# A change to a kernel

A Trainium2 kernel in Tile. Each change is traced through the code before it is run; then its result is given, and at the end why.

## The inputs

From the reference program:

~~~python
D_MODEL = 1024
BATCH = 1
SEQ = 256
DEPTH = 2
N_A_LAYERS = DEPTH // 2
N_B_LAYERS = DEPTH - N_A_LAYERS
A_HEADS = 8
A_HEAD_DIM = 128
A_WIDTH = A_HEADS * A_HEAD_DIM
A_CONV = 4
A_CHUNK = 64
B_HEADS = 16
B_GROUPS = 2
B_HPG = B_HEADS // B_GROUPS
B_HEAD_DIM = 64
B_WIDTH = B_HEADS * B_HEAD_DIM
N_BRANCH = 3
L_CMP = 32
CMP_STRIDE = 16
CMP_HIDDEN = 256
L_SLC = 64
N_SEL = 16
WINDOW = 512
Q_BLOCK = 64
NUM_BUCKETS = 32
MAX_DISTANCE = 128
EPS = 1e-6
NEG_INF = -1e30
SEL_BOOST = 1e9
CHUNK = 64
N_MIXERS = 2
N_SB_LAYERS = (DEPTH + 1) // 2
N_RG_LAYERS = DEPTH // 2
SB_HEADS = 16
SB_HEAD_DIM = D_MODEL // SB_HEADS
Q_BLOCK_2 = 128
RG_WIDTH = D_MODEL
RG_BLOCKS = 16
RG_BLOCK_DIM = RG_WIDTH // RG_BLOCKS
RG_CONV = 4
RG_C = 8.0
D_FF = 4 * D_MODEL
_drawn_inputs = setup_inputs
def setup_inputs(seed=0):
    out = dict(first_inputs(seed))
    for name, value in second_inputs(seed + 1).items():
        if name != "x":
            out[name + "_2"] = value
    return out
def setup_inputs(seed=0):
    import zlib
    import numpy as np
    out = dict(_drawn_inputs(seed))
    spreads = {}
    factors = {'rel_bias': 4.528,
     'ada_b': 2.994,
     'norm_g': 6.985,
     'a_onorm_g': 8.0,
     'kv_norm_g': 8.0,
     'cmp_pos_k': 8.0,
     'cmp_pos_v': 8.0,
     'cmp_k_w1': 4.197,
     'cmp_k_w2': 4.169,
     'norm_mix_2': 5.027,
     'norm_mlp_2': 3.659,
     'rg_conv_b_2': 5.342,
     'rg_b_a_2': 64.0,
     'rg_b_x_2': 49.05,
     'norm_final_2': 7.561}
    for name, (base, spread) in spreads.items():
        noise = np.random.default_rng([zlib.crc32(name.encode()), seed]).standard_normal(out[name].shape)
        drawn = base * np.exp(spread * noise) if base else spread * noise
        out[name] = __import__('jax').numpy.asarray(drawn.astype(out[name].dtype))
    for name, factor in factors.items():
        out[name] = (out[name] * factor).astype(out[name].dtype)
    return out
~~~

## The kernel

This version passes the check below. Parts that the changes do not touch are left out, as marked.

~~~python
import math
from contextlib import ExitStack
import numpy as np
import concourse.bass as bass
import concourse.tile as tile
from concourse import mybir
from concourse._compat import with_exitstack
F32 = mybir.dt.float32
F32R = mybir.dt.float32r
AF = mybir.ActivationFunctionType
OP = mybir.AluOpType
PSUM = bass.MemoryType.PSUM
DRAM = bass.MemoryType.DRAM
P = 128
T = 256
NB = 8
D = 1024
BIG = 1e30
EPS = 1e-6
NC = 15
_V = {}
def _vec_layout():
    at = 0
    for name, n in [
        ("ada_b0", 24), ("ada_b1", 24), ("norm_g0", 8), ("norm_g1", 8), ("kv_g", 8), ("final_g", 8),
        ("mix0", 8), ("mix1", 8), ("mlp0", 8), ("mlp1", 8), ("norm_final", 8), ("aconv", 96), ("rconv", 32),
        ("rconv_b", 8), ("rb_a", 8), ("rb_x", 8), ("lam", 8), ("onorm", 1), ("pos_k", 16), ("pos_v", 16),
        ("dt", 1), ("alog", 1),
    ]:
        _V[name] = (at, n)
        at += n
    return at
NV = _vec_layout()
_C = {}
def _const_layout():
    at = 0
    for name, n in [
        ("ident", 128), ("dmask", 128), ("lvl", 512), ("lv0", 32), ("bd32", 128), ("idp", 32), ("sel127", 128),
        ("flip", 128), ("rowmask", 1), ("sbmask", 384), ("lrev", 128),
    ]:
        _C[name] = (at, n)
        at += n
    return at
NCST = _const_layout()
def _consts():
    c = np.zeros((P, NCST), np.float32)
    def put(name, a):
        at, n = _C[name]
        c[:, at:at + n] = np.asarray(a, np.float32).reshape(P, n)
# ... lines 50 to 71 left out
def _bias_consts():
# ... lines 73 to 79 left out
    for k in range(384):
        if d[k] >= 0:
            c[b[k], k] = 1.0
        else:
            c[32:, k] = BIG
    return c
@with_exitstack
def block_kernel(ctx, tc, I, out, stop=None):
    nc = tc.nc
    pe, act, dve, pool, sync = nc.tensor, nc.scalar, nc.vector, nc.gpsimd, nc.sync
    cst = ctx.enter_context(tc.tile_pool(name="cst", bufs=1))
    wp = ctx.enter_context(tc.tile_pool(name="wp", bufs=4))
    xp = ctx.enter_context(tc.tile_pool(name="xp", bufs=2))
    sp = ctx.enter_context(tc.tile_pool(name="sp", bufs=2))
    psm = ctx.enter_context(tc.tile_pool(name="psm", bufs=2, space=PSUM))
    psd = ctx.enter_context(tc.tile_pool(name="psd", bufs=6, space=PSUM))
    dram = ctx.enter_context(tc.tile_pool(name="dram", bufs=1, space=DRAM))
    vec = cst.tile([P, NV], F32, name="vec")
    sync.dma_start(vec, I["vecs"])
    cc = cst.tile([P, NCST - 512], F32, name="cc")
    ones = cst.tile([P, P], F32, name="ones")
    pool.memset(ones, 1.0)
    def V(name, i=None):
        at, n = _V[name]
        return vec[:, at:at + n] if i is None else vec[:, at + i:at + i + 1]
    def C(name, a=0, n=None):
        at, m = _C[name]
        return cc[:, at + a:at + (m if n is None else a + n)]
    ident = C("ident")
    def bank():
        return psd.tile([P, 512], F32, name="bk")
    def load(name, u, p=None):
        raw = p.tile([P, D], F32, name="raw") if p else wp.tile([P, D], F32, name="raw", bufs=6)
        sync.dma_start(raw, I[name][u])
        return raw
    def split_w(raw_u, eng=None, p=wp):
        b = 4
        H = p.tile([P, 1024], F32R, name="wH", bufs=b)
        L = p.tile([P, 1024], F32R, name="wL", bufs=b)
        act.activation(H, raw_u, AF.Copy)
        (eng or dve).tensor_tensor(L, raw_u, H, OP.subtract)
        return H, L
    def units(name, us, on_pool=lambda u: False, ahead=1, raw=(), first=()):
        yield from first[:-ahead]
        q = list(first[-ahead:])
        for i, u in enumerate(us):
            q.append(split_w(raw[i] if i < len(raw) else load(name, u), pool if on_pool(u) else dve))
            if len(q) > ahead:
                yield q.pop(0)
        yield from q
    PE_ORDER = {mybir.EngineType.PE}
    early = []
    def ahead_of(name=None, us=()):
        if name:
            early.append([split_w(load(name, u), pool, wx) for u in us])
    clock = [0.0]
    queue = []
    def start(gen, wait=0.0):
        queue.append([clock[0] + wait, gen])
    def later(wait, cost, fn):
        def gen():
            fn()
            yield cost, None
        start(gen(), wait)
    def spend(cost):
        clock[0] += cost
        while queue:
            e = min(queue, key=lambda e: e[0])
            if e[0] > clock[0]:
                break
            cost, wait = next(e[1], (0.0, None))
            clock[0] += cost
            if wait is None:
                queue.remove(e)
            else:
                e[0] = clock[0] + wait
    def drain():
        while queue:
            spend(0.1)
    def proj(ps, W, X):
        for k in range(NB):
            proj_k(ps, W, X, k)
            spend(0.327)
    def proj_many(pss, Ws, X):
        for k in range(NB):
            for ps, W in zip(pss, Ws):
                proj_k(ps, W, X, k)
    def proj_k(ps, W, X, k, fresh=True, last=True):
        h, l = [w[:, k * P:(k + 1) * P] for w in W]
        xH, xL = X[0][k], X[1][k]
        pe.matmul(ps, h, xH, start=fresh and k == 0, stop=False)
        pe.matmul(ps, h, xL, start=False, stop=False)
        pe.matmul(ps, l, xH, start=False, stop=last and k == NB - 1)
    def split_x(x, k, g=None, tag="x"):
        H = xp.tile([P, T], F32R, name=f"{tag}H{k}")
        L = xp.tile([P, T], F32R, name=f"{tag}L{k}")
        if g is None:
            act.activation(H, x, AF.Copy)
            dve.tensor_tensor(L, x, H, OP.subtract)
        else:
            act.activation(H, x, AF.Copy, scale=g)
            dve.scalar_tensor_tensor(L, x, g, H, OP.mult, OP.subtract)
        return H, L
    def split_all(xs, g=None, tag="x"):
        r = [split_x(x, k, None if g is None else g(k), tag) for k, x in enumerate(xs)]
        return [a for a, _ in r], [b for _, b in r]
    def add_split(X, x, k, g=None):
        for a, b in zip(X, split_x(x, k, g)):
            a.append(b)
    def proj_t(ps, Ws, X, t, nk, n, u0=0, pin=False):
        for u, (H, L) in enumerate(Ws):
            for i in range(nk):
                k = (u0 + u) * nk + i
                h, l = H[:, i * n:(i + 1) * n], L[:, i * n:(i + 1) * n]
                s = slice(t * P, (t + 1) * P)
                first = pe.matmul(ps, X[0][k][:, s], h, start=(k == 0), stop=False)
                if pin and u + i == 0:
                    tc.keep_in_program_order(first)
                pe.matmul(ps, X[1][k][:, s], h, start=False, stop=False)
                pe.matmul(ps, X[0][k][:, s], l, start=False, stop=(k == NB - 1))
    class OutProj:
        def __init__(self, name, n=NB, on_pool=lambda u: False):
            self.u, self.n, self.k = units(name, range(n), on_pool), n, 0
            self.acc = None
        def step(self, y):
            if self.acc is None:
                self.acc = [p.tile([P, 512], F32, name=m).rearrange("p (a t) -> p a t", a=2)
                            for p, m in ((psm, "mm"), (psm, "mm"), (psd, "bk"), (psd, "bk"))]
            H, L = next(self.u)
            yH, yL = y
            end = self.k == self.n - 1
            for n in range(NB):
                o = self.acc[n // 2][:, n % 2, :]
                s = slice(n * P, (n + 1) * P)
                pe.matmul(o, H[:, s], yH, start=self.k == 0 and n % 2 == 0, stop=False)
                pe.matmul(o, H[:, s], yL, start=False, stop=False)
                pe.matmul(o, L[:, s], yH, start=False, stop=end and n % 2 == 1)
                spend(0.327)
            self.k += 1
        def out(self, n):
            return self.acc[n // 2][:, n % 2, :]
    def rsqrt(y, x, tag):
        n = int(np.prod(x.shape[1:]))
        t = sp.tile([P, 2, 16], F32, name=tag + "n")
        hx, t = t[:x.shape[0], 0, :n], t[:x.shape[0], 1, :n]
        if len(x.shape) == 3:
            hx, t = [v.rearrange("p (a b) -> p a b", a=x.shape[1]) for v in (hx, t)]
        i32 = mybir.dt.int32
# ... lines 228 to 230 left out
        for _ in range(3):
            if n <= 2:
# ... lines 233 to 235 left out
                for i in range(n):
                    c = slice(i, i + 1)
                    dve.scalar_tensor_tensor(y[:, c], t[:, c], 1.5, y[:, c], OP.add, OP.mult)
            else:
                dve.tensor_tensor(t, y, y, OP.mult)
                dve.tensor_tensor(t, t, hx, OP.mult)
                dve.scalar_tensor_tensor(y, t, 1.5, y, OP.add, OP.mult)
    def row_of(ps, col):
        return pe.transpose(ps, col.to_broadcast([P, P]), ident)
    class Stats:
        def __init__(self, n=1):
            self.ps = bank()[:, 0:2 * n].rearrange("p (t n) -> p t n", t=2)
            self.acc = []
        def square(self, x, k, g=1.0):
            s = xp.tile([P, T], F32, name=f"h{k}", bufs=1)
            act.activation(s, x, AF.Square, scale=g)
            if k:
                pool.tensor_tensor(self.acc[-1], self.acc[-1], s, OP.add)
            else:
                self.acc.append(s)
        def squares(self, xs, g=None):
            for k, x in enumerate(xs):
                self.square(x, k, g(k) if g else 1.0)
        def add(self, x, k):
            s = xp.tile([P, T], F32, name=f"h{k}", bufs=1)
            act.activation(s, x, AF.Square)
            for t in range(2):
                pe.matmul(self.ps[:, t, :], s[:, t * P:(t + 1) * P], ones[:, 0:1], start=k == 0 and t == 0, stop=k == NB - 1 and t == 1)
        def sums(self):
            for i, sq in enumerate(self.acc):
                for t in range(2):
                    pe.matmul(self.ps[:, t, i:i + 1], sq[:, t * P:(t + 1) * P], ones[:, 0:1], start=True, stop=True)
        def rstd_cols(self, tag):
            ms = sp.tile([P, 2], F32, name="ms")
            dve.tensor_scalar(ms, self.ps[:, :, 0], 1.0 / D, EPS, OP.mult, OP.add)
            rc = sp.tile([P, 2], F32, name=tag + "c")
            rsqrt(rc, ms, "ms")
            return rc
        def rstd(self, tag):
            rc = self.rstd_cols(tag)
            return rows_of(rc, tag), rc
    def rows_of(rc, tag):
        ps = psd.tile([P, T], F32, name="bk")
        for t in range(2):
            tc.keep_in_program_order(row_of(ps[:, t * P:(t + 1) * P], rc[:, t:t + 1]))
        r = sp.tile([P, T], F32, name=tag)
        act.activation(r, ps, AF.Copy)
        return r
    def lockstep(lanes, n=1):
        for _ in range(n):
            for l in list(lanes):
                if next(l, 1) == 1:
                    lanes.remove(l)
    def finish(xs):
        for k in range(NB):
            sync.dma_start(out[:, k, :], xs[k])
    def table(name):
        tc.keep_in_program_order(act.preload_act_table_set(name))
    table("natural_log_exp_and_others")
    crow = wp.tile([P, D], F32, name="raw", bufs=6)
    sync.dma_start(crow, I["c"].partition_broadcast(P))
    sil = cst.tile([P, D], F32, name="sil")
# ... lines 298 to 300 left out
    mods = [cst.tile([P, 24], F32, name=f"mod{l}") for l in range(2)]
    def ada(l, u, p=None):
        raw = load("ada", 24 * l + u, p)
        dve.tensor_tensor_reduce(out=raw, in0=raw, in1=sil, scale=1.0, scalar=V(f"ada_b{l}", u), op0=OP.mult, op1=OP.add,
                                 accum_out=mods[l][:, u:u + 1])
    def scale_(l, k):
        return mods[l][:, 2 * k:2 * k + 1]
    def shift_(l, k):
        return mods[l][:, 2 * k + 1:2 * k + 2]
    def gate_(l, k):
        return mods[l][:, 16 + k:17 + k]
    with ExitStack() as ph:
        ph.enter_context(tc.manual_schedule(engines={mybir.EngineType.PE, mybir.EngineType.SP}))
        dp = ph.enter_context(tc.tile_pool(name="dp", bufs=1))
        gs = dp.tile([P, NB], F32, name="gs")
        gb = dp.tile([P, NB], F32, name="gb")
        wba = dp.tile([P, NB, 64], F32, name="wba")
        with tc.tile_pool(name="ap", bufs=7) as ap:
            sync.dma_start(cc[:, 0:P], I["consts"][:, 0:P])
            x = []
            xa = xp.tile([P, NB, T], F32, name="r", bufs=1)
# ... lines 322 to 326 left out
            X = [], []
            for k in range(NB):
# ... lines 329 to 338 left out
                if k in (1, 2, 3):
                    for i in range(2):
                        u = len(w0)
                        w0.append(split_w(load("a_in", u), pool if i else dve, ap if u > 1 else wp))
                hk = xp.tile([P, T], F32, name=f"h{k}", bufs=1)
                pool.tensor_tensor(hk, x[k], rs, OP.mult)
                dve.scalar_tensor_tensor(gs[:, k:k + 1], scale_(0, k), 1.0, V("norm_g0", k), OP.add, OP.mult)
                act.activation(hk, hk, AF.Identity, bias=shift_(0, k), scale=gs[:, k:k + 1])
                add_split(X, hk, k)
                h.append(hk)
                if k == 3:
                    sync.dma_start(wba, I["w_ba"])
                for j in range(4) if k == 3 else [k] if k > 3 else []:
                    for i in range(6):
                        proj_k(ps0[i], w0[i], X, j, fresh=i % 2 == 0, last=i % 2 == 1)
                    pe.matmul(ba, wba[:, j, :], h[j], start=(j == 0), stop=(j == NB - 1))
            sync.dma_start(cc[:, P:], I["consts"][:, P:NCST - 512])
        order = list(range(24, 26)) + list(range(6, 24)) + list(range(26, 32))
        wu = units("a_in", order, on_pool=lambda u: True, raw=[load("a_in", u) for u in order[:6]])
        dq = ph.enter_context(tc.tile_pool(name="dq", bufs=2))
        coef = dp.tile([64, 1], F32, name="coef")
        lg = dp.tile([64, T], F32, name="lg")
        t1 = dp.tile([64, T], F32, name="lgt")
# ... lines 362 to 375 left out
        gcd = dram.tile([8, T], F32, name="gcd")
        sync.dma_start(gcd, lg[ar, :])
        E = dp.tile([P, 8, 2, P], F32, name="E")
        sync.dma_start(E, bass.AP(tensor=gcd[:].tensor, offset=gcd[:].offset, ap=[[0, P], [T, 8], [1, T]]))
        cb = dp.tile([P, 2, 64], F32, name="cb")
        gc = cb[:, :, 32:40]
        ngc = dp.tile([P, 2, 8], F32, name="ngc")
        eg = dp.tile([P, 8], F32, name="eg")
        egl = dp.tile([P, 8], F32, name="egl")
        fac = dp.tile([P, 2, 4, 2, 2], F32, name="fac")
        beta = dp.tile([P, 2, 8], F32, name="beta")
        pool.memset(fac, 128.0 ** -0.5)
        def decay():
            pcb = psd.tile([P, 2, 64], F32, name="bk")
# ... lines 390 to 398 left out
            pgl = psd.tile([P, 8], F32, name="bk")
# ... lines 400 to 404 left out
        awc = dp.tile([P, 96], F32, name="awc")
        dve.tensor_scalar(awc, V("aconv"), 0.5, None, OP.mult)
        ong = dp.tile([P, 1], F32, name="ong")
        dve.tensor_scalar(ong, V("onorm"), 0.5, None, OP.mult)
        qkv = {}
        oh = dp.tile([P, 4, 4], F32, name="oh")
        pool.memset(oh, 0.0)
        for i in range(4):
            pool.memset(oh[:, i, i:i + 1], 1.0)
        prow = {}
        def qkv_block(pr, i):
# ... lines 416 to 418 left out
            else:
                ps = psm.tile([P, T], F32, name="mm")
                proj(ps, next(wu), X)
            y = dq.tile([P, T], F32, name="cv", bufs=3)
            w = [awc[:, b + 24 * t:b + 24 * t + 1] for t in range(4)]
# ... lines 424 to 426 left out
            f = dq.tile([P, T], F32, name=f"qkv{i}", bufs=4 if i in (2, 3) else 2)
# ... lines 428 to 431 left out
            if i < 4:
                sq = dq.tile([P, T], F32, name="sq", bufs=3)
                act.activation(sq, f, AF.Square)
                def sums():
                    if i == 0:
                        prow[pr] = bank()
                    pe.matmul(prow[pr][0:4, 0:T], oh[:, i], sq, start=i == 0, stop=i == 3)
                    if i == 3:
                        start(prepare(pr, pr % 2), 0.5)
                later(4.5 if pr else 8.0, 0.43, sums)
        lv = C("lvl").rearrange("p (n b t) -> p n b t", n=4, b=4)
        bd32 = C("bd32").rearrange("p (b t) -> p b t", b=4)
        idp = C("idp")
        hc = [(h2, c) for h2 in range(2) for c in range(2)]
        def prepare(pr, lane):
# ... lines 447 to 449 left out
            col = dq.tile([P, 4, 2, 4], F32, name=f"col{lane}")
            rr, rf, xs = col[:, 0], col[:, 1], col[:, 2]
            nr = dq.tile([P, T], F32, name="sq", bufs=3)[0:4]
# ... lines 453 to 463 left out
            with tc.issue_after(last.ins):
                for d in hd:
                    pool.tensor_tensor(E[:, d], E[:, d], dm, OP.add)
                    for c in range(2):
                        act.activation(E[:, d, c], E[:, d, c], AF.Exp, bias=ngc[:, c, d:d + 1])
            yield 0.1, 3.5
            ma = dq.tile([P, 2, 2, 2, P], F32, name=f"ma{lane}")
            kq = dq.tile([P, 2, 2, 2, P], F32, name="kq", bufs=1)
# ... lines 472 to 481 left out
            rv = dq.tile([P, 2, 3, P], F32, name=f"rv{lane}")
# ... lines 483 to 498 left out
            q1 = dq.tile([P, 2, P], F32, name=f"q1{lane}")
# ... lines 500 to 503 left out
        def four(a):
            return a.unsqueeze(1).to_broadcast([P, 4, 32])
        def delta(pr, lane):
# ... lines 507 to 509 left out
            mb = dq.tile([P, 4, P], F32, name=f"mb{lane}", bufs=1)
            dve.tensor_tensor(mb, ma[:, :, :, 0, :].rearrange("p h c t -> p (h c) t"),
                              C("bd32").unsqueeze(1).to_broadcast([P, 4, P]), OP.mult)
            uc = dq.tile([P, 2, 4, 32], F32, name=f"qs{lane}", bufs=1)
# ... lines 514 to 520 left out
            for n in range(1, 5):
# ... lines 522 to 524 left out
                z = dq.tile([P, 4, 4, 32], F32, name=f"z{lane}", bufs=1)
# ... lines 526 to 535 left out
            pz = bank()[:, 0:P].rearrange("p (n t) -> p n t", n=4)
            for i, (h2, c) in enumerate(hc):
                for e, o in zip(ev, od):
                    pe.matmul(pz[o, i], ma[e, h2, c, 0, o], uc[e, 1, i], start=True, stop=True)
            z = dq.tile([P, 4, 64], F32, name=f"vn0{lane}", bufs=1)[:, :, 0:32]
            for o in od:
                act.activation(z[o], pz[o], AF.Copy)
            u = dq.tile([P, 4, P], F32, name=f"mb{lane}", bufs=1)
            ti = dq.tile([P, 4, 64], F32, name=f"S{lane}", bufs=1)[0:64]
# ... lines 545 to 558 left out
            pw = bank()[:, 0:T].rearrange("p (n t) -> p n t", n=4)
            for i, (h2, c) in enumerate(hc):
                pe.matmul(pw[64:128, i], ma[0:64, h2, c, 0, 64:128], ti[:, i], start=True, stop=True)
            w = dq.tile([P, 4, 64], F32, name=f"qs{lane}", bufs=1)
# ... lines 563 to 571 left out
            vn0 = dq.tile([P, 2, P], F32, name=f"vn0{lane}", bufs=1)
# ... lines 573 to 577 left out
            S = dq.tile([P, 2, P], F32, name=f"S{lane}", bufs=1)
# ... lines 579 to 585 left out
            r1 = dq.tile([P, 2, P], F32, name=f"z{lane}", bufs=1)
# ... lines 587 to 592 left out
            qs = dq.tile([P, 2, P], F32, name=f"qs{lane}", bufs=1)
# ... lines 594 to 599 left out
            vn1 = dq.tile([P, 2, P], F32, name=f"S{lane}", bufs=1)
# ... lines 601 to 607 left out
            o = dq.tile([P, 2, 3, P], F32, name=f"rv{lane}")[:, :, 0:2]
            ss = dq.tile([P, 2, 2, 2], F32, name=f"ss{lane}")
            act.activation(o[:, 0], po[:, 0], AF.Copy)
            dve.tensor_tensor(o[:, 1], po[:, 1], qs, OP.add)
            for c in range(2):
                for h2 in range(2):
                    act.activation(sp.tile([P, T], F32, name="sq")[:, 0:P], o[:, c, h2, :], AF.Square, accum_out=ss[:, 0, c, h2:h2 + 1])
# ... lines 615 to 626 left out
            oT = dq.tile([P, 2, T], F32, name=f"ma{lane}")
# ... lines 628 to 631 left out
        def z_block(hd):
            ps = psm.tile([P, T], F32, name="mm")
            proj(ps, next(wu), X)
            e = xp.tile([P, T], F32, name=f"h{hd}", bufs=1)
            act.activation(e, ps, AF.Tanh, scale=0.5)
            dve.scalar_tensor_tensor(e, e, 1.0, ps, OP.add, OP.mult)
            return e
        sz = []
        for pr in range(4):
            for i in range(6):
                qkv_block(pr, i)
                if pr == 0 and i < 2:
                    sz.append(z_block(i))
            if pr < 2:
                start(delta(pr, pr % 2))
        ys = []
        op = OutProj("a_out", on_pool=lambda u: True)
        def y_split():
            hd = len(ys)
            if hd < len(sz) and o_all[hd // 2] is not None:
                y = dq.tile([P, T], F32, name="cv", bufs=3)
                dve.tensor_tensor(y, o_all[hd // 2][:, hd % 2, :], sz[hd], OP.mult)
                ys.append(split_x(y, hd, ong))
        for hd in range(2, 8):
            sz.append(z_block(hd))
            y_split()
        for hd in range(8):
            while len(ys) <= hd:
                spend(0.1)
                y_split()
# ... lines 662 to 669 left out
        S = [], []
# ... lines 671 to 676 left out
    with ExitStack() as ph:
        np_ = ph.enter_context(tc.tile_pool(name="np", bufs=1))
        cs = ExitStack()
        cp = cs.enter_context(tc.tile_pool(name="cp", bufs=1))
        bc = cp.tile([48, 384], F32, name="bc")
        sync.dma_start(bc[0:32], I["bias_c"][0:32])
        rbm = cp.tile([16, 384], F32, name="rbm")
        sync.dma_start(rbm, I["bias_c"][32:48])
        rb = cp.tile([32, 16], F32, name="rb")
# ... lines 686 to 689 left out
        bd = dram.tile([16, 384], F32, name="bd")
        sync.dma_start(bd, rbm)
        Bn = np_.tile([P, 16, T], F32, name="Bn")
        for a in range(0, 16, 4):
            src = bd[a:a + 4, :]
            sync.dma_start(Bn[:, a:a + 4, :], bass.AP(tensor=src.tensor, offset=src.offset,
                                                      ap=[[1, P], [384, 4], [1, T]]))
        ku = units("kv_b", range(4), on_pool=lambda u: True)
        kps = [bank()[:, 0:T] for _ in range(4)]
        for i in (0, 2):
            proj_many(kps[i:i + 2], [next(ku), next(ku)], S)
            if i == 0:
                st.sums()
# ... lines 703 to 706 left out
        VV = np_.tile([P, 2, T], F32, name="VV")
        vu = list(units("kv_v", range(2), on_pool=lambda u: True))
        vps = [psm.tile([P, T], F32, name="mm") for _ in range(2)]
        rs, rc = st.rstd("rs")
        for t in range(2):
            proj_t(vps[t], vu, S, t, 4, T, pin=True)
        gs = np_.tile([P, NB], F32, name="gs")
        h = []
        X = [], []
        for k in range(NB):
            hk = xp.tile([P, T], F32, name=f"h{k}", bufs=1)
# ... lines 718 to 720 left out
            add_split(X, hk, k)
            h.append(hk)
        for t in range(2):
            act.activation(VV[:, t, :], vps[t], AF.Copy, scale=rc[:, t:t + 1])
        KK = cp.tile([P, 2, T], F32, name="KK")
# ... lines 726 to 728 left out
        def stack_k(x, name):
            H = [np_.tile(list(x.shape), F32R, name=f"{name}{g}") for g in range(2)]
            L = np_.tile(list(x.shape), F32R, name=f"{name}L")
            for g in range(2):
                act.activation(H[g][half[g]], x[half[g]], AF.Copy)
                act.activation(H[g][half[1 - g]], x[half[g]], AF.Copy)
                dve.tensor_tensor(L[half[g]], x[half[g]], H[g][half[g]], OP.subtract)
            return H, L
        def score(ps, q, g, k):
            pe.matmul(ps, q, k[0], start=True, stop=False)
            pe.matmul(ps, q[half[g]], k[1], start=False, stop=True)
        KH, KL = stack_k(KK, "KK")
        tk = [cp.tile([P, 2, T], F32, name=f"tk{i}") for i in range(2)]
        for i in range(2):
            for g in range(2):
                r = slice(64 * g, 64 * g + 64)
                dve.tensor_tensor(tk[i][0:64, g, :], kps[i][r], rs[r], OP.mult)
                dve.tensor_tensor(tk[i][64:128, g, 0:T - 1], kps[i][r, 1:], rs[r, 1:], OP.mult)
        kc = cp.tile([P, 16], F32, name="kc")
        pool.memset(kc, 0.0)
        vc = np_.tile([16, P], F32, name="vc")
        w2 = np_.tile([P, 2, 2, 64], F32, name="w2")
        sync.dma_start(w2, I["cmp_w2"])
        def compress(i):
            blk = cp.tile([P, 16, 2, 16], F32, name="blk", bufs=2)
            pool.memset(blk, 0.0)
            for g in range(2):
                tv = tk[i][:, g, :].rearrange("p (c i w) -> p i c w", i=8, w=2)
                for a in range(2):
                    pos = V("pos_v" if i else "pos_k")[:, 8 * a:8 * a + 8]
                    pool.tensor_tensor(blk[:, 8 * a:8 * a + 8, g, 0:NC], tv[:, :, a:a + NC, 0],
                                       pos.unsqueeze(2).to_broadcast([P, 8, NC]), OP.add)
            blk = blk.rearrange("p m g c -> p m (g c)")
            b2 = cp.tile([P, 16, 2, 32], F32R, name="b2", bufs=2)
            act.activation(b2[:, :, 0], blk, AF.Copy)
            dve.tensor_tensor(b2[:, :, 1], blk, b2[:, :, 0], OP.subtract)
            ps = bank()[0:64, 0:T]
            for u, (H, L) in enumerate(units("cmp_w1", range(4 * i, 4 * i + 4), on_pool=lambda u: u%2==0)):
                for m in range(4):
                    c = slice(m * T, m * T + T)
                    def high(**k):
                        pe.matmul(ps, b2[:, 4 * u + m].rearrange("p a c -> p (a c)"), H[:, c], **k)
                    if u + m == 0:
                        high(start=True, stop=False)
                    pe.matmul(ps[0:32], b2[:, 4 * u + m, 0], L[:, c], start=False, stop=False)
                    if u + m > 0:
                        high(start=False, stop=u + m == 6)
                yield 0.86, 3.0
            hd = cp.tile([32, T], F32, name="hd", bufs=2)
            act.activation(hd, ps[32:64], AF.Copy)
            dve.tensor_tensor(hd, hd, ps[0:32], OP.add)
            ht = cp.tile([32, T], F32, name="ht", bufs=2)
            act.activation(ht, hd, AF.Tanh, scale=0.5)
            dve.scalar_tensor_tensor(ht, ht, 1.0, hd, OP.add, OP.mult)
            yield 0.0, 2.2
            pht = bank().rearrange("p (a t) -> p a t", a=2)
            for hh in range(2):
                pe.transpose(pht[:, hh, 0:32], ht[:, hh * P:hh * P + P], ident[0:32, 0:32])
            hs = cp.tile([P, 2, 32], F32, name="hs", bufs=2)
            act.activation(hs, pht[:, :, 0:32], AF.Copy)
            yield 0.2, 0.6
            pc = bank()
            for g in range(2):
                for hh in range(2):
                    b = hs[:, hh, g * 16:g * 16 + NC]
                    if i == 0:
                        pe.matmul(pc[64 * g:64 * g + 64, 0:NC], w2[:, 0, hh, :], b, start=(hh == 0), stop=(hh == 1))
                    else:
                        pe.matmul(pc[0:NC, 64 * g:64 * g + 64], b, w2[:, 1, hh, :], start=(hh == 0), stop=(hh == 1))
            if i == 0:
                act.activation(kc[:, 0:NC], pc[:, 0:NC], AF.Copy, scale=0.5)
                kcs.extend(stack_k(kc, "kc"))
            else:
                act.activation(vc[0:NC], pc[0:NC, 0:P], AF.Copy, scale=0.5)
            yield 0.9, None
        wg = cp.tile([P, NB, 48], F32, name="wg")
        sync.dma_start(wg, I["w_gate"])
        G = np_.tile([P, 2, 3, 16], F32, name="G")
        def gates():
            pg = bank()
            for t in range(2):
                for k in range(NB):
                    pe.matmul(pg[:, 48 * t:48 * t + 48], h[k][:, t * P:(t + 1) * P], wg[:, k, :],
                              start=(k == 0), stop=(k == NB - 1))
            gr = cp.tile([P, 96], F32, name="gr")
            act.activation(gr, pg[:, 0:96], AF.Copy)
            yield 3.4, 0.6
            pg = bank()
            pe.matmul(pg[:, 0:96], C("flip"), gr, start=True, stop=True)
            act.activation(G.rearrange("p t b h -> p (t b h)"), pg[:, 0:96], AF.Tanh, scale=0.5)
            dve.tensor_scalar(G, G, 1.0, 0.25, OP.add, OP.mult)
            dve.tensor_scalar(G[:, 0, 0, :], G[:, 0, 0, :], C("rowmask"), None, OP.mult)
            yield 0.2, None
        kcs = []
        seq = [0, 1, 2, 3]
        for j in range(NB):
            seq.extend(range(8 + 3 * j, 11 + 3 * j))
            if j < 4:
                seq.append(4 + j)
        bu = units("b_in", seq, ahead=1, on_pool=lambda u: False)
        q = []
        def query():
            j = len(q)
            ps = psm.tile([P, T], F32, name="mm")
            proj(ps, next(bu), X)
            qj = [np_.tile([P, T], F32R, name=f"q{j}{g}") for g in range(2)]
            for g in range(2):
                a, b, c = [v.rearrange("p (t x) -> p t x", t=2) for v in (qj[g][half[g]], qj[g][half[1 - g]], ps[half[g]])]
                act.activation(a, c[:, :, ::-1], AF.Copy, scale=-0.125)
                dve.scalar_tensor_tensor(b, c[:, :, ::-1], -0.125, a, OP.mult, OP.subtract)
            q.append(qj)
        ph.enter_context(tc.manual_schedule(engines=PE_ORDER))
        start(compress(0), 2.0)
        for j in range(4):
            query()
            if j == 1:
                start(compress(1), 2.0)
            if j == 2:
                start(gates(), 0.0)
        drain()
        cs.close()
        nq = ph.enter_context(tc.tile_pool(name="nq", bufs=2))
        y_all = [None] * NB
        flip = C("flip")
        def heads(j):
            N0 = nq.tile([P, 2, 288], F32, name="N0")
            N1 = nq.tile([P, 2, 512], F32, name="N1")
            st = nq.tile([P, 2, 2, 2, 3], F32, name="st")
            mn, sm = st[:, 0], st[:, 1]
            Pv = []
            for g in range(2):
                hd = 8 * g + j
# ... lines 861 to 866 left out
                B = Bn[:, hd, :]
# ... lines 868 to 872 left out
                ]
                Pv.append(pv)
                for t in range(2):
                    for b in range(3):
# ... lines 877 to 886 left out
            for g in range(2):
                for t in range(2):
                    for b in range(3):
                        n = Pv[g][t][b][0]
                        (dve if t else pool).tensor_scalar(n, n, sm[:, g, t, b:b + 1], None, OP.mult)
            yield 1.1, 9
            pts = []
            for g in range(2):
                pt = nq.tile([P, 2, 384], F32, name="pt")
                pc_ = nq.tile([16, T], F32, name="pc")
                for b in range(2):
# ... lines 898 to 903 left out
                    if b == 0:
                        act.activation(pt[:, b, :], tb[:, 0:384], AF.Copy)
                    else:
                        dve.tensor_copy(pt[:, b, :], tb[:, 0:384])
                    act.activation(pc_[0:n, b * P:b * P + P], tb[0:n, 384:512], AF.Copy)
                pts.append((pt, pc_))
                yield 0.9, 0.8
            oA, oB = bank().rearrange("p (a t) -> p a t", a=2), bank()
            for g in range(2):
                r = slice(64 * g, 64 * g + 64)
                pt, pc_ = pts[g]
                for b in range(2):
                    v0, v1 = VV[:, 0, b * P + 64 * g:b * P + 64 * g + 64], VV[:, 1, b * P + 64 * g:b * P + 64 * g + 64]
                    pe.matmul(oA[r, b, 0:P], v0, pt[:, b, 0:P], start=True, stop=True)
                    pe.matmul(oA[r, b, P:T], v0, pt[:, b, P:T], start=True, stop=False)
                    pe.matmul(oA[r, b, P:T], v1, pt[:, b, T:], start=False, stop=True)
                pe.matmul(oB[r, 0:P], vc[0:7, r], pc_[0:7, 0:P], start=True, stop=True)
                pe.matmul(oB[r, P:T], vc[0:NC, r], pc_[0:NC, P:T], start=True, stop=True)
                if g == 0:
                    yield 1.1, 0.6
            y = nq.tile([P, T], F32, name="y")
            t1 = nq.tile([P, T], F32, name="yt")
            dve.tensor_tensor(y, oA[:, 0, :], sz[j][1], OP.mult)
            dve.tensor_tensor(t1, oA[:, 1, :], sz[j][2], OP.mult)
            pool.tensor_tensor(y, y, t1, OP.add)
            dve.tensor_tensor(t1, oB[:, 0:T], sz[j][0], OP.mult)
            pool.tensor_tensor(y, y, t1, OP.add)
            y_all[j] = split_x(y, j)
            yield 1.1, None
        sz = []
        for j in range(NB):
            start(heads(j))
            zz = []
            for b in range(3):
                ps = psm.tile([P, T], F32, name="mm")
                proj(ps, next(bu), X)
                e = nq.tile([P, T], F32, name=f"sz{b}")
                act.activation(e, ps, AF.Tanh, scale=0.5)
                dve.scalar_tensor_tensor(e, e, 1.0, ps, OP.add, OP.mult)
                zz.append(e)
                if b == 2:
                    sz.append(zz)
            if j < 4:
                query()
            ada(1, 16 + j)
        op = OutProj("b_out")
        while op.k < 8:
            while y_all[op.k] is None:
                spend(0.1)
            op.step(y_all[op.k])
        drain()
        st = Stats(2)
        fg = np_.tile([P, NB], F32, name="fg")
        dve.tensor_tensor(fg, V("final_g"), V("mix0"), OP.mult)
        S = [], []
        for k in range(NB):
            dve.scalar_tensor_tensor(x[k], op.out(k), gate_(1, k), x[k], OP.mult, OP.add)
            add_split(S, x[k], k, fg[:, k:k + 1])
            st.square(x[k], k)
        st.squares(x, lambda k: V("final_g", k))
    if stop == "B":
        return finish(x)
    wx = ctx.enter_context(tc.tile_pool(name="wx", bufs=4))
    with ExitStack() as ph:
        np_ = ph.enter_context(tc.tile_pool(name="bp", bufs=1))
        nq = ph.enter_context(tc.tile_pool(name="bq", bufs=2))
        cm = np_.tile([P, 512], F32, name="cm")
        sync.dma_start(cm, I["consts"][:, NCST - 512:])
        sbmask, lrev = cm[:, 0:384], cm[:, 384:]
        VV = np_.tile([P, 2, D], F32, name="VV")
        vps = []
        for c in range(2):
            ps = [bank() if c else psm.tile([P, 512], F32, name="mm") for _ in range(2)]
            for u, W in enumerate(units("sb_v", range(4 * c, 4 * c + 4))):
                for t in range(2):
                    proj_t(ps[t], [W], S, t, 2, 512, u)
            vps.append(ps)
            if c == 0:
                st.sums()
        nn = sp.tile([P, 4, 2], F32, name="nn")
# ... lines 984 to 999 left out
        y_all = [None] * NB
        su = units("sb_qk", range(16))
        table("natural_log_exp_and_others")
        sp8 = cst.tile([P, 2, NB], F32, name="sp8")
# ... lines 1004 to 1009 left out
        def sb_heads(j, q, k):
            zm = nq.tile([P, 2, 384], F32, name="zm")
            sf = nq.tile([P, 2, 384], F32, name="sf")
# ... lines 1013 to 1024 left out
            for g in range(2):
                rb_ = bank()
                pe.matmul(rb_[:, 0:384], lrev, sf[:, g, :], start=True, stop=False)
                pe.matmul(rb_[:, P:T], ones, sf[:, g, T:], start=False, stop=True)
                dve.tensor_tensor(zm[:, g, :], zm[:, g, :], rb_[:, 0:384], OP.subtract)
            act.activation(zm, zm, AF.Exp)
            yield
            ob = bank()
            for g in range(2):
# ... lines 1034 to 1036 left out
                pe.matmul(ob[r, 0:P], v0, zm[:, g, 0:P], start=True, stop=True)
                pe.matmul(ob[r, P:T], v0, zm[:, g, P:T], start=True, stop=False)
                pe.matmul(ob[r, P:T], v1, zm[:, g, T:], start=False, stop=True)
            y_all[j] = split_x(ob[:, 0:T], j)
        lanes = []
        for j in range(NB):
            qk = []
            for i in range(2):
                ps = psm.tile([P, T], F32, name="mm")
                proj(ps, next(su), S)
                f = nq.tile([P, T], F32, name=f"qk{i}", bufs=3)
                dve.scalar_tensor_tensor(f, ps, 1.0 if i else 0.125, rs, OP.mult, OP.mult)
                qk.append(f)
                lockstep(lanes, 1)
            lanes.append(sb_heads(j, *qk))
        ahead_of("mlp1_0", range(4))
        op = OutProj("sb_o")
# ... lines 1054 to 1060 left out
        S = [], []
# ... lines 1062 to 1067 left out
    def mlp(l, S, st, g_next, *then):
        nf = 32
        with tc.tile_pool(name=f"mp{l}", bufs=2) as mp, tc.manual_schedule(engines=PE_ORDER):
            w1u = units(f"mlp1_{l}", range(4, nf), first=early.pop())
            ps = [bank()[:, 0:T] for _ in range(3)]
            proj_many(ps, [next(w1u) for _ in range(3)], S)
            st.sums()
            rc = st.rstd_cols("rs")
            ps.append(bank()[:, 0:T])
            proj(ps[3], next(w1u), S)
            r = rows_of(rc, "rs")
            op = OutProj(f"mlp2_{l}", nf)
            us = []
            def square(ps):
                re = mp.tile([P, T], F32, name="re")
                u = mp.tile([P, T], F32, name="u")
                dve.tensor_tensor(re, ps, r, OP.mult)
                dve.scalar_tensor_tensor(u, re, 0.0, re, OP.max, OP.mult)
                uH = mp.tile([P, T], F32R, name="uH", bufs=6)
                uL = mp.tile([P, T], F32R, name="uL", bufs=6)
                act.activation(uH, u, AF.Copy)
                dve.tensor_tensor(uL, u, uH, OP.subtract)
                us.append((uH, uL))
            for f in range(4, nf):
                p = bank()[:, 0:T]
                proj(p, next(w1u), S)
                if f == 4:
                    for q in ps:
                        square(q)
                op.step(us.pop(0))
                square(p)
                if f == nf - 6:
                    ahead_of(*then)
            for u in us:
                op.step(u)
            st = Stats()
            S = [], []
            for k in range(NB):
                dve.tensor_tensor(x[k], op.out(k), x[k], OP.add)
                if g_next:
                    add_split(S, x[k], k, V(g_next, k))
                else:
                    st.add(x[k], k)
            if g_next:
# ... lines 1112 to 1116 left out
    with ExitStack() as ph:
        np_ = ph.enter_context(tc.tile_pool(name="rp", bufs=1))
        nq = ph.enter_context(tc.tile_pool(name="rq", bufs=2))
        bdw = [np_.tile([P, NB, P], F32, name=f"bd{i}") for i in range(2)]
        for i in range(2):
            sync.dma_start(bdw[i], I["rg_bd"][i])
        hb = np_.tile([P, 2, NB], F32, name="hb")
        dve.tensor_scalar(hb[:, 0], V("rb_a"), 0.5, None, OP.mult)
        dve.tensor_scalar(hb[:, 1], V("rb_x"), 0.5, None, OP.mult)
        ph.enter_context(tc.manual_schedule(engines=PE_ORDER))
        ru = units("rg_in", list(range(9, 16, 2)) + list(range(0, 16, 2)), on_pool=lambda u: u != 9, first=early.pop())
        first = [bank()[:, 0:T] for _ in range(3)]
        proj_many(first, [next(ru) for _ in range(3)], S)
        st.sums()
        rc = st.rstd_cols("rs")
        first.append(bank()[:, 0:T])
        proj(first[3], next(ru), S)
        rs = rows_of(rc, "rs")
        bt, y_all = [None] * NB, [None] * NB
        def evacuate(ps):
            xr = nq.tile([P, T], F32, name="xr", bufs=6)
            dve.tensor_tensor(xr, ps, rs, OP.mult)
            return xr
        def recurrent(k, xr, wait):
            at = _V["rconv"][0] + k
            w = [vec[:, at + 8 * t:at + 8 * t + 1] for t in range(4)]
            xc = nq.tile([P, T], F32, name="xc", bufs=4)
# ... lines 1144 to 1146 left out
            def gates():
                pr = bank().rearrange("p (a t) -> p a t", a=2)
                ri = nq.tile([P, 2, T], F32, name="ri")
                for a in range(2):
                    pe.matmul(pr[:, a, :], bdw[a][:, k, :], xc, start=True, stop=True)
                for a in range(2):
                    act.activation(ri[:, a, :], pr[:, a, :], AF.Tanh, bias=hb[:, a, k:k + 1], scale=0.5)
                wv = nq.tile([P, T], F32, name="wv")
                a_ = np_.tile([P, T], F32, name=f"a{k}")
                dve.tensor_scalar(wv, ri[:, 0, :], 1.0, sp8[:, 1, k:k + 1], OP.add, OP.mult)
                act.activation(a_, wv, AF.Exp, scale=-1.0)
                act.activation(wv, wv, AF.Tanh)
                m_ = np_.tile([P, T], F32, name=f"m{k}")
                last[0] = act.activation(m_, a_, AF.Square)
                dve.scalar_tensor_tensor(m_, m_, 1.0, wv, OP.add, OP.mult)
                b_ = np_.tile([P, T], F32, name=f"b{k}")
                dve.scalar_tensor_tensor(b_, ri[:, 1, :], 1.0, xc, OP.add, OP.mult)
                bt[k] = a_, m_, b_
            later(wait, 0.87, gates)
        def scan(k):
            a_, m_, b_ = bt[k]
            with tc.issue_after(last[0].ins):
                last[0] = act.activation(m_, m_, AF.Sqrt, scale=0.0625)
            dve.tensor_tensor(b_, b_, m_, OP.mult)
            dve.tensor_tensor_scan(b_, a_, b_, 0.0, OP.mult, OP.add)
        def gelu(k, u):
            t1 = nq.tile([P, T], F32, name="t1")
            act.activation(t1, u, AF.Square)
            dve.tensor_scalar(t1, t1, 0.044715, 1.0, OP.mult, OP.add)
            dve.tensor_tensor(t1, t1, u, OP.mult)
            with tc.issue_after(last[0].ins):
                act.activation(t1, t1, AF.Tanh, scale=math.sqrt(2.0 / math.pi))
            dve.scalar_tensor_tensor(u, t1, 1.0, u, OP.add, OP.mult)
            b_ = bt[k][2]
            dve.tensor_tensor(u, b_, u, OP.mult)
            y_all[k] = split_x(u, k)
        last = [None]
        xrs = [evacuate(p) for p in first]
        for k in range(4, NB):
            ps = psm.tile([P, T], F32, name="mm")
            proj(ps, next(ru), S)
            xrs.append(evacuate(ps))
            for i in (2 * k - 8, 2 * k - 7):
                recurrent(i, xrs[i], 4.5)
        ahead_of("mlp1_1", range(4))
        us = []
        op = OutProj("rg_o")
        for k in range(NB):
            ps = psm.tile([P, T], F32, name="mm")
            proj(ps, next(ru), S)
            us.append(evacuate(ps))
            if k == 3:
                drain()
                for i in range(NB):
                    scan(i)
                for i in range(k):
                    gelu(i, us[i])
            if k >= 3:
                gelu(k, us[k])
        for k in range(NB):
            op.step(y_all[k])
        st = Stats()
        S = [], []
# ... lines 1210 to 1221 left out
    for k in range(NB):
        (pool if k in (3, 7) else dve).tensor_tensor(x[k], x[k], rs, OP.mult)
    for k in range(0, NB, 2):
        (act if k % 4 else sync).dma_start(out[:, k:k + 2, :], xa[:, k:k + 2, :])
def _pack_b(w):
    k, n = w.shape
    return w.reshape(k // P, P, n // P, P).transpose(2, 1, 0, 3).reshape(n // P, P, k)
def _fm(v):
    return np.asarray(v).reshape(-1, P).T
def pack(inp):
    g = {k: np.asarray(v) for k, v in inp.items()}
    A = {}
    A["x"] = g["x"][0].T.reshape(NB, P, T).transpose(1, 0, 2)
    vecs = np.zeros((P, NV), np.float32)
    def put(name, a):
        at, n = _V[name]
        vecs[:a.shape[0], at:at + n] = a
    for l in range(2):
        put(f"ada_b{l}", _fm(g["ada_b"][l])[:, [x for k in range(NB) for x in (8 + k, k)] + list(range(16, 24))])
        put(f"norm_g{l}", _fm(g["norm_g"][l]))
        put(f"mix{l}", _fm(g["norm_mix_2"][l]))
# ... lines 1243 to 1263 left out
    A["bias_c"] = _bias_consts()
    order = [x for k in range(NB) for x in (8 + k, k)] + list(range(16, 24))
    cols = np.concatenate([np.arange(P * x, P * x + P) for x in order])
    A["ada"] = g["ada_w"][:, :, cols].transpose(0, 2, 1).reshape(48, P, D)
# ... lines 1268 to 1277 left out
    def pack_t(w, kb):
        n = D // kb
        w = w.reshape(NB // kb, kb, P, w.shape[1] // n, n).transpose(3, 0, 2, 1, 4)
        return w.reshape(-1, P, D)
    w = g["kv_w"]
    col = lambda i: w[:, i * P:(i + 1) * P]
    A["kv_b"] = _pack_b(np.concatenate([col(0), col(1), col(2), col(4)], 1))
    A["kv_v"] = pack_t(np.concatenate([col(3), col(5)], 1), 4)
# ... lines 1286 to 1293 left out
    blk = lambda i, j: qz[i][:, j * P:(j + 1) * P]
# ... lines 1295 to 1305 left out
        for hd in range(16):
# ... lines 1307 to 1314 left out
def kernel(**inputs):
    import concourse.bacc as bacc
    from concourse.bass_utils import run_bass_kernel_spmd
    arrays = pack(inputs)
    nc = bacc.Bacc("TRN2", target_bir_lowering=False, num_devices=1)
    I = {k: nc.dram_tensor(k, a.shape, mybir.dt.from_np(a.dtype), kind="ExternalInput").ap() for k, a in arrays.items()}
    out = nc.dram_tensor("out", (P, NB, T), F32, kind="ExternalOutput").ap()
    with tile.TileContext(nc, schedule_with_timeline_sim=True) as tc:
        block_kernel(tc, I, out)
    r = run_bass_kernel_spmd(nc, [arrays], core_ids=[0])
    y = r.results[0]["out"]
    return np.ascontiguousarray(y.transpose(1, 0, 2).reshape(D, T).T).reshape(1, T, D)
~~~

## The check

Each version is built for the chip and then run in the instruction-level simulator with its race detector on. The run must end, and the outputs must be finite and agree with the reference within bounds. A version can fail by a data race, a semaphore race, a deadlock, NaN or inf, wrong values, a read of memory that it has not written, or a refusal by the build. The simulator fills memory that was never written with NaN and refuses most reads of bytes that still belong to an earlier tile. Tile gives a tile its slot at its first write; tiles of one tag take their slots in the order in which the code first writes them, while other ready work may be reordered; a deadlock over slots is found when the kernel is built.

## Change 1, to the kernel above

~~~diff
--- before.py
+++ after.py
@@ -112,18 +112,17 @@
         raw = p.tile([P, D], F32, name="raw") if p else wp.tile([P, D], F32, name="raw", bufs=6)
         sync.dma_start(raw, I[name][u])
         return raw
-    def split_w(raw_u, eng=None, p=wp):
-        b = 4
+    def split_w(raw_u, eng=None, p=wp, b=4):
         H = p.tile([P, 1024], F32R, name="wH", bufs=b)
         L = p.tile([P, 1024], F32R, name="wL", bufs=b)
         act.activation(H, raw_u, AF.Copy)
         (eng or dve).tensor_tensor(L, raw_u, H, OP.subtract)
         return H, L
-    def units(name, us, on_pool=lambda u: False, ahead=1, raw=(), first=()):
+    def units(name, us, on_pool=lambda u: False, ahead=1, raw=(), first=(), **k):
         yield from first[:-ahead]
         q = list(first[-ahead:])
         for i, u in enumerate(us):
-            q.append(split_w(raw[i] if i < len(raw) else load(name, u), pool if on_pool(u) else dve))
+            q.append(split_w(raw[i] if i < len(raw) else load(name, u), pool if on_pool(u) else dve, **k))
             if len(q) > ahead:
                 yield q.pop(0)
         yield from q
@@ -749,8 +748,9 @@
         vc = np_.tile([16, P], F32, name="vc")
         w2 = np_.tile([P, 2, 2, 64], F32, name="w2")
         sync.dma_start(w2, I["cmp_w2"])
+        cu = units("cmp_w1", range(8), on_pool=lambda u: u%2==0, ahead=2, p=cp, b=3)
         def compress(i):
-            blk = cp.tile([P, 16, 2, 16], F32, name="blk", bufs=2)
+            blk = cp.tile([P, 16, 2, 16], F32, name="blk")
             pool.memset(blk, 0.0)
             for g in range(2):
                 tv = tk[i][:, g, :].rearrange("p (c i w) -> p i c w", i=8, w=2)
@@ -759,11 +759,12 @@
                     pool.tensor_tensor(blk[:, 8 * a:8 * a + 8, g, 0:NC], tv[:, :, a:a + NC, 0],
                                        pos.unsqueeze(2).to_broadcast([P, 8, NC]), OP.add)
             blk = blk.rearrange("p m g c -> p m (g c)")
-            b2 = cp.tile([P, 16, 2, 32], F32R, name="b2", bufs=2)
+            b2 = cp.tile([P, 16, 2, 32], F32R, name=f"b2")
             act.activation(b2[:, :, 0], blk, AF.Copy)
             dve.tensor_tensor(b2[:, :, 1], blk, b2[:, :, 0], OP.subtract)
             ps = bank()[0:64, 0:T]
-            for u, (H, L) in enumerate(units("cmp_w1", range(4 * i, 4 * i + 4), on_pool=lambda u: u%2==0)):
+            for u in range(4):
+                H, L = next(cu)
                 for m in range(4):
                     c = slice(m * T, m * T + T)
                     def high(**k):
@@ -773,18 +774,20 @@
                     pe.matmul(ps[0:32], b2[:, 4 * u + m, 0], L[:, c], start=False, stop=False)
                     if u + m > 0:
                         high(start=False, stop=u + m == 6)
-                yield 0.86, 3.0
-            hd = cp.tile([32, T], F32, name="hd", bufs=2)
+                yield 0.86, 2.0
+            if i == 0:
+                start(compress(1))
+            hd = cp.tile([32, T], F32, name="hd")
             act.activation(hd, ps[32:64], AF.Copy)
             dve.tensor_tensor(hd, hd, ps[0:32], OP.add)
-            ht = cp.tile([32, T], F32, name="ht", bufs=2)
+            ht = cp.tile([32, T], F32, name="ht")
             act.activation(ht, hd, AF.Tanh, scale=0.5)
             dve.scalar_tensor_tensor(ht, ht, 1.0, hd, OP.add, OP.mult)
             yield 0.0, 2.2
             pht = bank().rearrange("p (a t) -> p a t", a=2)
             for hh in range(2):
                 pe.transpose(pht[:, hh, 0:32], ht[:, hh * P:hh * P + P], ident[0:32, 0:32])
-            hs = cp.tile([P, 2, 32], F32, name="hs", bufs=2)
+            hs = cp.tile([P, 2, 32], F32, name="hs")
             act.activation(hs, pht[:, :, 0:32], AF.Copy)
             yield 0.2, 0.6
             pc = bank()
@@ -820,11 +823,11 @@
             dve.tensor_scalar(G[:, 0, 0, :], G[:, 0, 0, :], C("rowmask"), None, OP.mult)
             yield 0.2, None
         kcs = []
-        seq = [0, 1, 2, 3]
+        seq = list(range(5))
         for j in range(NB):
             seq.extend(range(8 + 3 * j, 11 + 3 * j))
-            if j < 4:
-                seq.append(4 + j)
+            if j < 3:
+                seq.append(5 + j)
         bu = units("b_in", seq, ahead=1, on_pool=lambda u: False)
         q = []
         def query():
@@ -838,11 +841,9 @@
                 dve.scalar_tensor_tensor(b, c[:, :, ::-1], -0.125, a, OP.mult, OP.subtract)
             q.append(qj)
         ph.enter_context(tc.manual_schedule(engines=PE_ORDER))
-        start(compress(0), 2.0)
-        for j in range(4):
+        start(compress(0), 2)
+        for j in range(5):
             query()
-            if j == 1:
-                start(compress(1), 2.0)
             if j == 2:
                 start(gates(), 0.0)
         drain()
@@ -943,7 +944,7 @@
                 zz.append(e)
                 if b == 2:
                     sz.append(zz)
-            if j < 4:
+            if j < 3:
                 query()
             ada(1, 16 + j)
         op = OutProj("b_out")
~~~

### Trace

1. The hunks in order.
- `split_w` gains `b=4` as a parameter. It touches tags `wH` and `wL` of whichever pool is `p`.
- `units` gains `**k` and hands it to `split_w`.
- One shared generator `cu` covers the eight `cmp_w1` units, with `ahead=2, p=cp, b=3`. This adds tags `wH` and `wL` to `cp`.
- `blk`, `b2`, `hd`, `ht` and `hs` fall from two buffers to the pool's one.
- `compress` takes its units by `next(cu)`. Its wait falls from 3.0 to 2.0, and `compress(0)` starts `compress(1)` after its loop.
- `seq` begins with five query units, and `query()` runs five times before `drain()`. The later queries run for `j < 3`.

2. Do the other callers keep their meaning? `split_w(load(name, u), pool, wx)` still binds `p=wx`, with `b=4`. Calls to `units` without extra keywords pass an empty `k`, so `wp` and 4 hold. In `cu`, the keywords `p` and `b` do not collide with the two positional arguments. This closes.

3. `units` with `ahead=2`. `first` is `()`, so both slices are empty. On the first `next`, units 0, 1 and 2 are split, `len(q)` is 3, and unit 0 comes out. Three slots of `wH` are full. On the second `next`, unit 3 is split and needs a slot. Does its release lie in work already emitted? The three matmul groups of unit 0, `high(...)` and `pe.matmul(ps[0:32], ..., L[:, c], ...)`, were emitted before `yield 0.86, 2.0`, so unit 3 waits only on earlier PE work. Middle: the call for unit 3 splits unit 5, into the slot of unit 2, already consumed. Last: unit 7 is split when unit 5 is fetched, and `yield from q` gives 6 and 7. Eight units come out and eight are taken.

4. Which half gets which unit? `compress(0)` takes 0 to 3 and starts `compress(1)` only after its loop, so `compress(1)` takes 4 to 7. The removed code used `range(4 * i, 4 * i + 4)`, the same numbers. The local `u` still runs 0 to 3, so `b2[:, 4 * u + m]` reaches index 15, `start=True` comes at `u + m == 0`, and `stop` comes at 3+3=6. `on_pool` sees the unit number; the even ones subtract on GpSimd, SBUF to SBUF, which never touches PSUM.

5. `start` inside a running generator. `spend` holds `e`, calls `next(e[1])`, and the queue grows by one. Afterwards `e[0]` is set to the clock plus 2.2. Nothing iterates over the queue during the call, and `e` is still in it. Can `compress(1)` be missed? `drain()` runs `while queue`, so both finish before `cs.close()`.

6. Single-buffer tags. Is an old tile read after the new one is written in the code?
- `blk`: its two readers precede the first yield of `compress(0)`. `compress(1)` then repeats `pool.memset(blk, 0.0)` over the whole tile, so column 15 is written.
- `b2`: its last reader is the matmul of `u = 3, m = 3`, emitted before `start(compress(1))`. Both halves of `b2` are written again before use.
- `hd`: both reads are in the same step as its write.
- `ht`: the transposes come one step later, at clock c+2.2. `compress(1)` runs its first trip at c, costs 0.86 and waits 2.0, so its second trip comes no earlier than c+2.86. It writes its own `ht` only after four trips. The transposes of `compress(0)` stand first in the manual PE order.
- `hs`: the final matmuls of `compress(0)` follow about 0.8 later, while `compress(1)` still has trips left. Even when `spend` catches up late, the minimum time picks them before `compress(1)` reaches its own `hs`.

So no slot wait points at a later PE instruction, and no cycle forms.

7. PSUM. `psd` has six `bk` banks. Can overlap exhaust them? At once there may be `ps` of `compress(1)`, `pg`, `pht` or `pc`, and `ps` of `compress(0)` until `hd` is formed. Every one is evacuated by ACT or DVE instructions emitted in the same step as the last matmul or straight after. The `kps` banks are read into `tk` and `KK` before any compression. The two `ps` tiles are separate banks, so `start=True` in one cannot clear `has_written` bits of the other; the Trainium skill limits that clear to one bank and the quadrants written. The order inside each `ps` is unchanged.

8. Raw loads. `load` still uses `wp` tag `raw` with six slots, shared by `cu` and `bu`. A raw tile is freed by its split, and that split waits on PE work already emitted, by step 3. No circular wait appears.

9. Query order. `seq` is 0 to 4; then 8,9,10,5; 11,12,13,6; 14,15,16,7; then threes up to 31. The consumer takes five queries, then three z units and one query for j = 0, 1, 2, then only z units. The counts agree: 8 + 24 = 32. `len(q)` is 5 when `heads(0)` starts and 8 after j = 2, so `q[j]` exists for each head. X is still held by the `xp` tiles then.

10. Space with `cp` open, in bytes.
- `cst`: 1280+4896+512+4096+192+64 = 11040.
- `wp`: 6·4096+8·4096 = 57344.
- `xp`: 8192+32768+8192 = 49152.
- `sp`: about 5100 visible.
- `np`: 16384+2048+32+6144+512+1024+192+384+16384+32 = 43136.
- `cp`: 1536+1536+64+2048+4096+64+2048+4096+1024+1024+256+1536+384 = 19712, plus 6·4096 = 24576, giving 44288.

The sum is about 210060, against about 208 KiB. About 2.9 KB is left. Hidden lines (298-300, 686-689, 703-706, 726-728) could hold more tiles, and the printed code does not show it. On the printed lines it fits. `wx` is opened only after this phase, and `nq` after `cs.close()`.

11. Pool lifetime. After `cs.close()`, could anything still allocate from `cp`? `cu` is exhausted by step 3, and `bu` uses `wp`. `kcs` and `vc` live in `np_`, written before `drain()` ends.

12. Weighing. No race, stale read or slot cycle appears. The riskiest new access is the `ht` and `hs` reuse by the overlapped `compress(1)`, closed by `yield 0.0, 2.2` against `yield 0.86, 2.0` repeated four times. The remaining doubt is space, with under 3 KB of margin. `heads` and `rsqrt` are partly left out but not altered. The forecast is that the version passes.

Verdict before the run: it passes the check (chance of passing: 85 in 100).

### Result

The version passed the check.

## Why change 1 passed

A near version deadlocked:

~~~text
DeadlockException: Deadlock detected!
Tile b2_3508 (needed by I-3509, InstActivation from kernel.py::762) is waiting for a slot of tag 'b2' (without tag= or offset=, a tile's tag is its name) of pool 'cp' (bufs=1); all of that tag's slots are held by b2_3402.
Tile wH_3520 (needed by I-3522, InstActivation from kernel.py::118) is waiting for a slot of tag 'wH' (without tag= or offset=, a tile's tag is its name) of pool 'cp' (bufs=3); all of that tag's slots are held by wH_3420, wH_3468, wH_3514.
[cut]
~~~

From that version to this one:

~~~diff
--- before.py
+++ after.py
@@ -749,4 +749,5 @@
         w2 = np_.tile([P, 2, 2, 64], F32, name="w2")
         sync.dma_start(w2, I["cmp_w2"])
+        cu = units("cmp_w1", range(8), on_pool=lambda u: u%2==0, ahead=2, p=cp, b=3)
         def compress(i):
             blk = cp.tile([P, 16, 2, 16], F32, name="blk")
@@ -763,5 +764,6 @@
             dve.tensor_tensor(b2[:, :, 1], blk, b2[:, :, 0], OP.subtract)
             ps = bank()[0:64, 0:T]
-            for u, (H, L) in enumerate(units("cmp_w1", range(4 * i, 4 * i + 4), on_pool=lambda u: u%2==0, ahead=2, p=cp, b=3)):
+            for u in range(4):
+                H, L = next(cu)
                 for m in range(4):
                     c = slice(m * T, m * T + T)
@@ -774,4 +776,6 @@
                         high(start=False, stop=u + m == 6)
                 yield 0.86, 2.0
+            if i == 0:
+                start(compress(1))
             hd = cp.tile([32, T], F32, name="hd")
             act.activation(hd, ps[32:64], AF.Copy)
@@ -825,5 +829,5 @@
             if j < 3:
                 seq.append(5 + j)
-        bu = units("b_in", seq, ahead=2, on_pool=lambda u: False)
+        bu = units("b_in", seq, ahead=1, on_pool=lambda u: False)
         q = []
         def query():
@@ -841,6 +845,4 @@
         for j in range(5):
             query()
-            if j == 1:
-                start(compress(1))
             if j == 2:
                 start(gates(), 0.0)
~~~

It could most easily have broken at `b2` and at the `wH`/`wL` slots of `cp`. With the manual order on PE (`tc.manual_schedule(engines=PE_ORDER)`), a tile that waits for a slot must wait only on PE work issued earlier. Two lines keep this. `start(compress(1))` stands after the four-trip loop, so every matmul that reads `compress(0)`'s `b2` precedes `compress(1)` on PE. The shared `cu` splits units in exactly the order in which they are consumed.

The near version started `compress(1)` at `j == 1`, with its own generator. Running the clock by hand (eight spends of 0.327 per query, 0.86 per trip), `compress(0)` had run two of its four trips at about 6.95. The next spend picked `compress(1)` first. Its matmuls then stood on PE ahead of `compress(0)`'s last two trips, which still needed the only `b2` slot. The message says this: `b2_3508` waits for the slot held by `b2_3402`. It also shows `wH_3520` waiting on `wH_3420`, `wH_3468` and `wH_3514`: likely two unread units of `compress(0)` and the first of `compress(1)`. The rule comes from the message and the stated slot rules. The change of `bu` from `ahead=2` to `ahead=1` concerns `wp`; the printed part of the message names only `cp`.

On a chip. No chip run of this version is shown, and a pass in the simulator leaves that open.

The trace in hindsight. The forecast was right. Steps 3, 4 and 6 decided it: the split order of `cu`, and `b2`'s last reader emitted before `start(compress(1))`.
Step 3, "three matmul groups of unit 0": unit 0 has eight matmuls, one `high` and one on `L` for each of its four `m`, all emitted before the yield.
Step 6, "hd: both reads": three instructions read `hd` (the add, the Tanh and the `scalar_tensor_tensor`), all still before the next yield.
Step 7, "in the same step as the last matmul or straight after": the compression `ps` is read only after a further `yield 0.86, 2.0`.
Step 10, `sp` "about 5100 visible": the printed tags give 4544 bytes, so the sum is 209504, not 210060, and about 3,300 bytes are left on the printed lines, not the "about 2.9 KB" of step 10 or the "under 3 KB" of step 12. It leaned on left-out lines; the build settles the space.
Step 12 calls `ht` and `hs` the riskiest, yet the near version broke on `b2` and `wH`.

To carry over. When two interleaved generators share a tag under manual PE order, after cutting its buffers check that every PE reader of the old tile is issued before the first PE reader of the new one, prefetched units included.
